# A change to a kernel

A Trainium2 kernel in raw Bass. Each change is traced through the code before it is run; then its result is given, and at the end why.

## The inputs

From the reference program:

~~~python
D_MODEL = 2048
BATCH = 1
SEQ = 256
DEPTH = 2
N_MIXERS = 2
N_RET_LAYERS = (DEPTH + 1) // 2
N_POOL_LAYERS = DEPTH // 2
EPS = 1e-6
N_RET_HEADS = 8
RET_QK_DIM = D_MODEL
RET_V_DIM = 2 * D_MODEL
RET_HEAD_QK = RET_QK_DIM // N_RET_HEADS
RET_HEAD_V = RET_V_DIM // N_RET_HEADS
RET_GATE_DIM = RET_V_DIM
RET_IN_COLS = 2 * RET_QK_DIM + RET_V_DIM + RET_GATE_DIM
RET_CHUNK = 128
ROPE_BASE = 10000.0
POOL_WIDTH = 2 * D_MODEL
POOL_WINDOWS = (2, 4, 8, 16)
POOL_GROUPS = len(POOL_WINDOWS)
POOL_GROUP_DIM = POOL_WIDTH // POOL_GROUPS
DEPTH_2 = 1
CHUNK = 64
PLE_DIM = 256
DN_HEADS = 16
DN_HEAD_DIM = 128
DN_WIDTH = DN_HEADS * DN_HEAD_DIM
SHORT_CONV = 4
CONV_CH = D_MODEL
CONV_KERNEL = 31
N_BRANCHES = 2
IN_SIZES = (3 * DN_WIDTH,
            DN_WIDTH,
            DN_HEADS,
            DN_HEADS,
            2 * CONV_CH,
            CONV_CH,
            N_BRANCHES * D_MODEL)
IN_COLS = sum(IN_SIZES)
_drawn_inputs = setup_inputs
def setup_inputs(seed=0):
    out = dict(first_inputs(seed))
    for name, value in second_inputs(seed + 1).items():
        if name != "x":
            out[name + "_2"] = value
    return out
def setup_inputs(seed=0):
    import zlib
    import numpy as np
    out = dict(_drawn_inputs(seed))
    spreads = {}
    factors = {'pool_b_grp': 8.0, 'b_gate_2': 8.0, 'b_dw_2': 3.751, 'ln_g_2': 2.978, 'ln_b_2': 8.0}
    for name, (base, spread) in spreads.items():
        noise = np.random.default_rng([zlib.crc32(name.encode()), seed]).standard_normal(out[name].shape)
        drawn = base * np.exp(spread * noise) if base else spread * noise
        out[name] = __import__('jax').numpy.asarray(drawn.astype(out[name].dtype))
    for name, factor in factors.items():
        out[name] = (out[name] * factor).astype(out[name].dtype)
    return out
~~~

## The kernel

This version passes the check below. Parts that the changes do not touch are left out, as marked.

~~~python
from contextlib import ExitStack
import concourse.bass as bass
import numpy as np
from concourse import mybir
F32 = mybir.dt.float32
F32R = mybir.dt.float32r
ALU = mybir.AluOpType
ACT = mybir.ActivationFunctionType
AX = mybir.AxisListType
P = 128
SEQ = 256
NT = SEQ // P
# ... lines 13 to 15 left out
QT = NB // P
# ... lines 17 to 33 left out
LV = 33
# ... lines 35 to 40 left out
D_PER, D_N = 4 * K16, 4
# ... lines 42 to 50 left out
G_AT = D_AT + D_PER * D_N
# ... lines 52 to 68 left out
T_N1, T_R, T_N2, T_P, T_N3, T_D, T_Y, T_X3 = 0, 4, 12, 16, 24, 28, 32, 36
M_N1, M_N2, M_FN, M_N3, M_POST, M_PLE = range(6)
def build(nc, dram):
    with ExitStack() as outer:
        sem_of = {}
        def sem(name):
            if name not in sem_of:
                sem_of[name] = outer.enter_context(nc.semaphore(name))
            return sem_of[name]
        def sb(stack, name, shape, dt=F32):
            return stack.enter_context(nc.sbuf_tensor(name, shape, dt))
        raw = sb(outer, "raw", [P, RING, KPC, NB])
        whi = sb(outer, "whi", [P, RING, KPC, NB], F32R)
        wlo = sb(outer, "wlo", [P, RING, KPC, NB], F32R)
        H = sb(outer, "H", [P, NT, DM])
        aH = sb(outer, "aH", [P, 16, SEQ], F32R)
        aL = sb(outer, "aL", [P, 16, SEQ], F32R)
        cols = sb(outer, "cols", [P, C_END])
        con = sb(outer, "con", [P, 4, P])
        ident, ones, upper, maskneg = (con[:, n, :] for n in range(4))
        part = sb(outer, "part", [P, 6, NT, 4])
        ssq = sb(outer, "ssq", [P, 6, NT])
        ms = sb(outer, "ms", [P, 6, NT])
# ... lines 92 to 98 stand in the diff
        with ExitStack() as s:
            XS = sb(s, "XS", [P, NT, DM])
        with ExitStack() as s:
            oH = sb(s, "oH", [P, 32, SEQ], F32R)
            oL = sb(s, "oL", [P, 32, SEQ], F32R)
            with ExitStack() as r:
                dmask = sb(r, "dmask", [P, RET_HEADS, 3 * P])
                rot = sb(r, "rot", [P, 2, NT, HALF])
                with ExitStack() as b:
                    sTL = sb(b, "sTL", [P, 3 * P], F32R)
                roped = sb(r, "roped", [P, NT, 2, 2, HALF])
                rt = sb(r, "rt", [P, 2, NT, 2, HALF])
                sT = rt[:].rearrange("p a t h n -> p (a t h n)")[:, 0:3 * P]
                qkT = sb(r, "qkT", [P, 2, 2, SEQ])
                vH = sb(r, "vH", [P, NT, NB], F32R)
                vL = sb(r, "vL", [P, NT, NB], F32R)
                zR = sb(r, "zR", [P, NT, NB])
                sTH = sb(r, "sTH", [P, 3 * P], F32R)
                oR = sb(r, "oR", [P, NT, NB])
                bst = sb(r, "bst", [P, NT, 6])
                mv = sb(r, "mv", [P, NT, 2])
                rvar = sb(r, "rvar", [P, NT])
                rrs = sb(r, "rrs", [P, NT])
# ... lines 122 to 135 left out
        with ExitStack() as s:
            oaH = sb(s, "oaH", [P, 16, SEQ], F32R)
            oaL = sb(s, "oaL", [P, 16, SEQ], F32R)
            with ExitStack() as r:
# ... lines 140 to 154 left out
                fold = sb(r, "fold", [P, 2 * DN_HEADS])
                cumT = sb(r, "cumT", [2 * DN_HEADS, P])
                xi = sb(r, "xi", [P, ROWS, BLK])
                xt = sb(r, "xt", [P, ROWS * BLK])
                with ExitStack() as b:
                    wbr = sb(b, "wbr", [P, 16, 32])
                    wbp = sb(b, "wbp", [P, 16, P], F32R)
                    bT = sb(b, "bT", [P, SEQ])
                    dtb = sb(b, "dtb", [P, DN_HEADS])
                    alog = sb(b, "alog", [P, DN_HEADS])
                    ea = sb(b, "ea", [P, DN_HEADS])
                    ad = sb(b, "ad", [P, NT, DN_HEADS])
                    sp1 = sb(b, "sp1", [P, NT, DN_HEADS])
                    sp2 = sb(b, "sp2", [P, NT, DN_HEADS])
                iU = sb(r, "iU", [P, NT, HG, P])
                vn = sb(r, "vn", [P, NT, HG, P])
                st = sb(r, "st", [P, HG, P])
                iT = sb(r, "iT", [P, NT, HG, P])
                ke = sb(r, "ke", [P, HG, P])
                sqn = sb(r, "sqn", [P, 2, NT, HG])
                se = sb(r, "se", [P, NT, HG])
                rse = sb(r, "rse", [P, NT, HG])
# ... lines 177 to 182 stand in the diff
            with ExitStack() as r:
                uT = sb(r, "uT", [P, 16, SEQ])
                zbT = sb(r, "zbT", [P, 16, SEQ])
                up = sb(r, "up", [P, QT, LONG - 1 + SEQ])
                wdw = sb(r, "wdw", [P, 16 * LONG])
                bg = sb(r, "bg", [P, NB])
                mx = sb(r, "mx", [P, NT, DM])
                sg = sb(r, "sg", [P, NT, NB])
                sg1 = sb(r, "sg1", [P, NT, NB])
                yl = sb(r, "yl", [P, QT, SEQ])
                yl2 = yl[:].rearrange("p (t x) n -> p t (x n)", t=NT)
                wl = sb(r, "wl", [P, QT * LONG])
                mean = sb(r, "mean", [P, SEQ])
                rln = sb(r, "rln", [P, SEQ])
                ln_tmp = (up[:].rearrange("p c n -> p (c n)")[:, 0:QT * SEQ], yl[:].rearrange("p c n -> p (c n)"))
            with ExitStack() as r:
                ubH = sb(r, "ubH", [P, 16, SEQ], F32R)
                ubL = sb(r, "ubL", [P, 16, SEQ], F32R)
            with ExitStack() as r:
                mo = sb(r, "mo", [P, NT, DM])
                eb = sb(r, "eb", [P, NT, DM])
                rpost = sb(r, "rpost", [P, DM])
# ... lines 205 to 213 left out
        block = outer.enter_context(nc.Block())
# ... lines 215 to 220 left out
        t_ps, t_hi, t_lo = sem("t_ps"), sem("t_hi"), sem("t_lo")
# ... lines 222 to 224 left out
        const_set = sem("const_set")
# ... lines 226 to 270 left out
        def _(sp):
# ... lines 272 to 289 left out
            def delta_dma(i, first):
                q = i * (D_PER // RING) + (D_AT // RING + 2)
                for j in range(D_PER):
# ... lines 293 to 312 left out
                            sp.dma_start(xn[r * BLK:(r + 1) * BLK],
                                         diag_in.rearrange("b m r c -> (b m) (r c)")).then_inc(xn_in, 16)
                    if j == LV - 4:
                        sp.wait_ge(inv_done, i + 1)
                        for r in range(P // BLK):
                            rows = diag_out.rearrange("b m (o r) c -> r (b m) o c", r=P // BLK)[r]
                            sp.dma_start(rows, xi[r * BLK:(r + 1) * BLK]).then_inc(scratch_out, 16)
                    if j == LV - 3:
                        sp.wait_ge(scratch_out, i * 128 + 144)
                        for b in range(P // BLK):
                            cut = slice(b * BLK, (b + 1) * BLK)
                            sp.dma_start(iU[cut].rearrange("p t h n -> p (t h) n")[:, :, cut],
                                         diag_out[b].rearrange("m r c -> r m c")).then_inc(u_in, 16)
            delta_dma(0, True)
            with sp.Fori(1, D_N) as i:
                delta_dma(i, False)
            with sp.Fori(G_AT // RING + 2, CHUNKS // RING) as i:
                for s in range(RING):
                    chunk(i, s)
            out = dram["out"].rearrange("(t p) n -> p t n", p=P)
            for u in range(4):
                sp.wait_ge(out_sb, NT * (u + 1))
                sp.dma_start(out[:, :, u * NB:(u + 1) * NB], eb[:, :, u * NB:(u + 1) * NB]).then_inc(stored, 16)
# ... lines 336 to 342 stand in the diff
            pool.wait_ge(hi_done, RING)
            pool.dma_start(rot[:], dram["rot"]).then_inc(rot_in, 16)
            pool.dma_start(dmask[:], dram["dmask"]).then_inc(rot_in, 16)
            def row_scale(use):
                pool.wait_ge(row_sum, use + 1)
                nc.gpsimd.tensor_scalar(ms[:, use], ssq[:, use], 1.0 / DM, EPS, ALU.mult, ALU.add).then_inc(row_ms, 1)
                pool.wait_ge(row_ms, use + 1)
                nc.gpsimd.tensor_tensor(rstd[:, use], ms[:, use], mhalf[:, 0:NT], ALU.pow).then_inc(row_rstd, 1)
            row_scale(M_N1)
            with pool.Fori(0, R_N) as i:
                pool.wait_ge(bst_done, i * (2 * NT) + 2 * NT)
                nc.gpsimd.tensor_tensor(rvar[:], mv[:, :, 1], epsilon[:, 0:NT], ALU.add).then_inc(rrs_done, 1)
                pool.wait_ge(rrs_done, i * 2 + 1)
                nc.gpsimd.tensor_tensor(rrs[:], rvar[:], mhalf[:, 0:NT], ALU.pow).then_inc(rrs_done, 1)
            pool.wait_ge(row_sq[M_N2], 8)
            pool.dma_start(pM[:], dram["pm"][0]).then_inc(pm_in, 16)
            row_scale(M_N2)
            def bias(i):
                pool.wait_ge(mix_hi, i * 4 + 4)
                pool.dma_start(pB[:], dram["pool_b"][i].to_broadcast([P, GDIM])).then_inc(pb_in, 16)
            bias(0)
            with pool.Fori(1, P_N) as i:
                pool.wait_ge(pb_used, i)
                pool.dma_start(pM[:], dram["pm"][i]).then_inc(pm_in, 16)
                bias(i)
            pool.wait_ge(t_ps, (T_P + 8) * 2)
# ... lines 369 to 383 left out
            pool.dma_start(alog[:], dram["a_log"].to_broadcast([P, DN_HEADS])).then_inc(ba_in, 16)
            pool.dma_start(wcv[:], dram["w_conv"]).then_inc(dn_in, 16)
            pool.dma_start(fold[:], dram["fold"]).then_inc(ba_in, 16)
            def eight(v):
                return v.rearrange("p t h -> p (t h)")
            def inverse(i):
                x = xn.rearrange("p (r c) -> p r c", c=BLK)
                pool.wait_ge(xn_in, i * 80 + 80)
                for n in range(BLK - 1):
                    rows, width = n // 4 + 1, BLK - 1 - n
                    at = i * (2 * BLK - 2) + 2 * n
                    if n:
                        pool.wait_ge(inv_t, at)
                    term = xt[:, 0:rows * width].rearrange("p (r c) -> p r c", c=width)
                    nc.gpsimd.tensor_tensor(term, xi[:, 0:rows, n:n + 1].to_broadcast([P, rows, width]),
                                            x[:, n:n + 1, n + 1:].to_broadcast([P, rows, width]),
                                            ALU.mult).then_inc(inv_t, 1)
                    pool.wait_ge(inv_t, at + 1)
                    ins = nc.gpsimd.tensor_tensor(xi[:, 0:rows, n + 1:], xi[:, 0:rows, n + 1:], term, ALU.add)
                    ins.then_inc(inv_t, 1)
                pool.wait_ge(inv_t, (i + 1) * (2 * BLK - 2))
                pool.sem_inc(inv_done, 1)
# ... lines 406 to 411 stand in the diff
                pool.wait_ge(en_sb, i * 4 + 1)
                nc.gpsimd.tensor_tensor(eight(gk[:]), eight(se[:]), half_up[:], ALU.pow).then_inc(gk_sb, 1)
                if i:
                    pool.wait_ge(rec_ps, (i - 1) * REC + VN1)
                nc.gpsimd.memset(iU[:], 0.0)
                inverse(i)
                pool.wait_ge(sqn_sb, i * 2 + 2)
                nc.gpsimd.tensor_scalar(eight(esq[:]), eight(sqn[:, 1]), EPS, P * EPS, ALU.add,
                                        ALU.mult).then_inc(esq_sb, 1)
            pool.wait_ge(tri_ps, D_N * TRI)
            pool.dma_start(wdw[:], dram["w_long"]).then_inc(g_in, 16)
            nc.gpsimd.memset(up[:, :, 0:LONG - 1], 0.0).then_inc(const_set, 1)
            pool.dma_start(bg[:], dram["b_gate"][0].to_broadcast([P, NB])).then_inc(bg_in, 16)
            out_scale(D_N - 1)
            with pool.Fori(1, 2 * G_N) as i:
                pool.wait_ge(gate_add, i)
                pool.dma_start(bg[:], dram["b_gate"][i].to_broadcast([P, NB])).then_inc(bg_in, 16)
            pool.wait_ge(t_ps, (T_Y + Y_N) * 2)
            pool.dma_start(pT[:], dram["pT"]).then_inc(tail_in, 16)
            pool.dma_start(rpost[:], dram["g_post"].to_broadcast([P, DM])).then_inc(tail_in, 16)
            pool.dma_start(rple[:], dram["g_ple"].to_broadcast([P, DM])).then_inc(tail_in, 16)
            row_scale(M_POST)
            row_scale(M_PLE)
        @block.scalar
        def _(act):
# ... lines 437 to 538 left out
            def group_tail(i, w):
                t_split_hi(i * 2 + (T_P + w), oH, i * 8 + 4 * w, lambda c: i * 8 + (C_PS + 4 * w + c))
# ... lines 541 to 573 left out
            def delta_late(i, n):
                if n == LV:
                    act.wait_ge(tri_ps, i * TRI + M1)
                    act.wait_ge(sqn_sb, i * 2 + 2)
                    nc.scalar.copy(even_blocks(flat(gm)), even_blocks(PS[:, 4:6])).then_inc(m1_sb, 1)
                if n == LV + 2:
                    act.wait_ge(tri_ps, i * TRI + M2)
                    nc.scalar.copy(low(gm), PS[:, 4:6].rearrange("p t (h n) -> p (t h) n", n=P)[:, :, 0:P // 2]
                                   ).then_inc(m1_sb, 1)
                    act.wait_ge(tri_ps, i * TRI + UP)
                    nc.scalar.copy(iU[:].rearrange("p t h n -> p (t h n)"), PS[:, 6:8].rearrange("p b n -> p (b n)")).then_inc(iu_sb, 1)
                if n == LV + 4:
                    act.wait_ge(rec_ps, i * REC + VN0)
                    nc.scalar.copy(vn[:, 0].rearrange("p h n -> p (h n)"), PS[:, 7]).then_inc(rec_sb, 1)
                if n == LV + 5:
                    act.wait_ge(rec_ps, i * REC + ST)
                    nc.scalar.copy(st.rearrange("p h n -> p (h n)"), PS[:, 4]).then_inc(rec_sb, 1)
                if n == LV + 6:
                    act.wait_ge(rec_ps, i * REC + R1)
                    for h in range(HG):
                        nc.scalar.activation(o[:, 1, h], heads(6)[:, 0, h], ACT.Copy,
                                             scale=scalar_of(ecum, i, 1, h)).then_inc(o1_sb, 1)
                    nc.scalar.copy(oD[:, 0], PS[:, 7]).then_inc(o1_sb, 1)
                if n == LV + 7:
                    act.wait_ge(rec_ps, i * REC + VN1)
                    nc.scalar.copy(vn[:, 1].rearrange("p h n -> p (h n)"), PS[:, 4]).then_inc(rec_sb, 1)
# ... lines 600 to 606 stand in the diff
                    w = wcv[:, bass.ds(i * (HG * TAPS) + ((1, 0, 2)[y] * 16 * TAPS + c * TAPS + TAPS - 1), 1)]
                    nc.scalar.activation(yD[:, c], half(2 * (y % 2), c), ACT.Copy, scale=w).then_inc(conv0_sb, 1)
            def delta(i, first):
                q = i * (D_PER // RING) + D_AT // RING
                for j in range(D_PER):
                    split_hi(q, j + RING)
                    if first and j in (1, 3):
                        norm3((j + 3) // 2)
                    if first and j == 4:
                        act.wait_ge(ba_in, 64)
                        for n in (0, 2, 3):
                            ins = nc.scalar.copy(wbp[:, :, n * 32:(n + 1) * 32], wbr[:])
                        ins.then_inc(small_hi, 1)
                        nc.scalar.activation(ea[:], alog[:], ACT.Exp).then_inc(ea_sb, 1)
                    if first and j == 6:
                        act.wait_ge(ba_ps, 1)
                        nc.scalar.copy(bT[:], PS[:, 4, 0:SEQ]).then_inc(cum_sb, 1)
                    delta_late(i, j)
                    if not first:
                        delta_late(i - 1, j + D_PER)
                    if j == 7:
                        if first:
                            act.wait_ge(dn_in, 16)
                        done(act, q, j)
                        conv_first(i, 0)
                        if first:
                            decays()
                    if first and j == 10:
                        act.wait_ge(ba_ps, 3)
                        nc.scalar.copy(cum[:].rearrange("p t h -> p (t h)"), PS[:, 4, 0:NT * DN_HEADS]).then_inc(cum_sb, 1)
                        nc.scalar.copy(cumT[:], PS[0:2 * DN_HEADS, 4, P:2 * P]).then_inc(cum_sb, 1)
                        act.wait_ge(cum_sb, 3)
                        nc.scalar.activation(ecum[:], cum[:], ACT.Exp).then_inc(cum_sb, 1)
                    if j == (11 if first else 8):
                        act.wait_ge(dt_sub, i + 1)
                        nc.scalar.activation(dT[:], dT[:], ACT.Exp).then_inc(dt_sb, 1)
                    if j in (10, 20, 27):
                        y = (j - 9) // 9
                        act.wait_ge(conv_tap, i * 36 + 12 * (y + 1))
                        nc.scalar.activation(kqv[:, y], yD[:], ACT.Silu).then_inc(kqv_sb, 1)
# ... lines 647 to 653 stand in the diff
                        act.wait_ge(q_ps, i + 1)
                        nc.scalar.activation(gm[:].rearrange("p t h n -> p t (h n)"), PS[:, 4:6], ACT.Square).then_inc(sq_sb, 1)
                done(act, q, D_PER - 1)
                nc.scalar.activation(zD[:], PS[:, 2:4], ACT.Silu).then_inc(zd_sb, 1)
            delta(0, True)
            with act.Fori(1, D_N) as i:
                delta(i, False)
            def gated(i, first):
                q = i * (G_PER // RING) + G_AT // RING
                for j in range(G_PER):
                    split_hi(q, j + RING)
                    if first:
                        delta_late(D_N - 1, j + D_PER)
                    if j == 15:
                        done(act, q, j)
                        nc.scalar.activation(sg[:], PS[:, 2:4], ACT.Sigmoid).then_inc(sgb_sb, 1)
                    if j == 23:
                        done(act, q, j)
                        nc.scalar.activation(zbT[:, bass.ds(i * QT, QT)].rearrange("p c n -> p (c n)"),
                                             PS[:, 4:6].rearrange("p b n -> p (b n)"), ACT.Silu).then_inc(zb_sb, 1)
                    if j == 31:
                        act.wait_ge(gate_add, i + 1)
# ... lines 676 to 748 left out
        def _(dve):
# ... lines 750 to 753 left out
            def t_split_lo(use, hi, lo, kt, scale, bank=6):
                for c in range(QT):
# ... lines 756 to 758 left out
                    if scale is None:
                        nc.vector.tensor_tensor(to, half(bank, c), h, ALU.subtract).then_inc(t_lo, 1)
                    else:
                        nc.vector.scalar_tensor_tensor(out=to, in0=half(bank, c), scalar=cols[:, bass.ds(scale(c), 1)],
                                                       in1=h, op0=ALU.mult, op1=ALU.subtract).then_inc(t_lo, 1)
# ... lines 764 to 858 left out
            def group_tail(i, w):
                t_split_lo(i * 2 + (T_P + w), oH, oL, i * 8 + 4 * w, lambda c: i * 8 + (C_PS + 4 * w + c))
            def group(i, first):
                q = i * (P_PER // RING) + P_AT // RING
                for j in range(P_PER):
# ... lines 864 to 884 left out
                    if j in (35, 39):
# ... lines 886 to 889 left out
                        dve.wait_ge(t_ps, i * 4 + (T_P + w) * 2)
# ... lines 891 to 962 left out
            def delta_late(i, n):
                if n == LV - 1:
# ... lines 965 to 967 left out
                if n == LV + 1:
# ... lines 969 to 973 left out
                    ins.then_inc(tu_sb, 1)
                if n == LV + 3:
                    dve.wait_ge(tri_ps, i * TRI + FIN)
                    up, right = slice(0, P // 2), slice(P // 2, P)
                    nc.vector.tensor_copy(iU[up].rearrange("p t h n -> p (t h) n")[:, :, right],
                                          PS[up, 4:6].rearrange("p t (h n) -> p (t h) n", n=P)[:, :, right]
                                          ).then_inc(fin_sb, 1)
                if n == LV + 6:
                    dve.wait_ge(rec_ps, i * REC + R1)
                    for h in range(HG):
                        ins = nc.vector.scalar_tensor_tensor(out=vb[:, 1, h], in0=heads(4)[:, 1, h],
                                                             scalar=scalar_of(necum, i, 1, h), in1=vb[:, 1, h],
                                                             op0=ALU.mult, op1=ALU.add)
                    ins.then_inc(vb1_sb, 1)
                if n == LV + 8:
                    dve.wait_ge(rec_ps, i * REC + O1)
                    dve.wait_ge(o1_sb, i * (HG + 1) + (HG + 1))
                    nc.vector.tensor_tensor(oD[:, 1], PS[:, 5], oD[:, 1], ALU.add).then_inc(o1s_sb, 1)
                if n == LV + 9:
                    dve.wait_ge(osq_sb, i + 1)
                    nc.vector.tensor_reduce(oms[:, 0], qk[:], AX.X, ALU.add).then_inc(omean_sb, 1)
                    dve.wait_ge(omean_sb, i * 2 + 1)
# ... lines 996 to 1002 stand in the diff
                        for h in range(HG):
# ... lines 1004 to 1010 stand in the diff
                for c in range(HG):
                    src = half(2 * (y % 2), c)
                    w = wcv[:, bass.ds(i * (HG * TAPS) + (at + c * TAPS + TAPS - 1 - k), 1)]
                    if k == 1:
                        dve.wait_ge(conv0_sb, i * 12 + (4 * y + c // 2 * 2 + 2))
                    else:
                        dve.wait_ge(conv_tap, i * 36 + (12 * y + HG * (k - 2) + c + 1))
                    nc.vector.scalar_tensor_tensor(out=yD[:, c, k:], in0=src[:, 0:SEQ - k], scalar=w, in1=yD[:, c, k:],
                                                   op0=ALU.mult, op1=ALU.add).then_inc(conv_tap, 1)
            def norms(i, n):
                dve.wait_ge(sq_sb, i * 2 + (n + 1))
                nc.vector.tensor_reduce(sqn[:, n], gm[:], AX.X, ALU.add).then_inc(sqn_sb, 1)
            def key_scales(i):
                dve.wait_ge(sqn_sb, i * 2 + 1)
                nc.vector.tensor_scalar(se[:], sqn[:, 0], EPS, None, ALU.add).then_inc(en_sb, 1)
                dve.wait_ge(en_sb, i * 4 + 1)
                nc.vector.reciprocal(rse[:], se[:]).then_inc(en_sb, 1)
                dve.wait_ge(en_sb, i * 4 + 2)
                group = beta[:, :, bass.ds(i * HG, HG)]
                nc.vector.tensor_tensor(en[:, 0], rse[:], group, ALU.mult).then_inc(en_sb, 1)
                nc.vector.scalar_tensor_tensor(out=en[:, 1], in0=rse[:], scalar=-1.0, in1=group, op0=ALU.mult,
                                               op1=ALU.mult).then_inc(en_sb, 1)
# ... lines 1033 to 1039 left out
            def delta(i, first):
                q = i * (D_PER // RING) + D_AT // RING
                for j in range(D_PER):
# ... lines 1043 to 1051 left out
                        nc.vector.tensor_tensor(wbp[:, :, 32:64], wbr[:], wbp[:, :, 0:32].bitcast(F32),
                                                ALU.subtract).then_inc(small_lo, 1)
                    delta_late(i, j)
                    if not first:
                        delta_late(i - 1, j + D_PER)
                    if first and j == 11:
                        dve.wait_ge(ba_ps, 4)
                        log_decays(i, heads(6))
                    if not first and j == 6:
                        dve.wait_ge(dt_in, i * (16 * NT))
                        log_decays(i, dT)
                    if j == 7:
                        if first:
                            bias_decays()
                        done(dve, q, j)
                        if first:
                            for k in range(1, TAPS):
                                conv(i, 0, k)
                            decays()
                    if not first and 7 <= j <= 9:
                        conv(i, 0, j - 6)
                    if j in (15, 23):
                        done(dve, q, j)
# ... lines 1075 to 1084 stand in the diff
                        dve.wait_ge(a_ps, i + 1)
                        for t in range(NT):
                            for h in range(HG):
                                ins = nc.vector.scalar_tensor_tensor(out=aT[:, t, h], in0=heads(4)[:, t, h],
# ... lines 1089 to 1095 stand in the diff
                        ins.then_inc(ke_sb, 1)
                    if 15 <= j <= 17:
                        conv(i, 1, j - 14)
                    if j == 21:
                        norms(i, 1)
                        dve.wait_ge(qk_ps, i + 1)
                        for t in range(NT):
                            for h in range(HG):
                                ins = nc.vector.scalar_tensor_tensor(out=qk[:, t, h], in0=heads(6)[:, t, h],
                                                                     scalar=en[:, 0, t, h:h + 1], in1=dT[:, t, h],
                                                                     op0=ALU.mult, op1=ALU.mult)
                        ins.then_inc(qk_sb, 1)
                    if 23 <= j <= 25:
                        conv(i, 2, j - 22)
                    if j == 28:
                        dve.wait_ge(v_ps, i + 1)
                        dve.wait_ge(gk_sb, i + 1)
                        for t in range(NT):
                            for h in range(HG):
                                ins = nc.vector.tensor_scalar(vb[:, t, h], heads(6)[:, t, h], gk[:, t, h:h + 1], None, ALU.mult)
                        ins.then_inc(vb_sb, 1)
            delta(0, True)
            with dve.Fori(1, D_N) as i:
# ... lines 1119 to 1127 left out
                        continue
                    dve.wait_ge(long_tap[c], i * LONG + k)
                    to = yl[:, c] if k < LONG - 1 else uT[:, bass.ds(i * QT + c, 1)].rearrange("p a n -> p (a n)")
                    nc.vector.scalar_tensor_tensor(out=to, in0=up[:, c, k:k + SEQ], scalar=w, in1=yl[:, c],
                                                   op0=ALU.mult, op1=ALU.add).then_inc(long_tap[c], 1)
            OWN = 20
            def gated(i, first):
                q = i * (G_PER // RING) + G_AT // RING
                k = OWN
                for j in range(2 * K16):
                    split_lo(q, j + RING)
                    if first:
                        delta_late(D_N - 1, j + D_PER)
                    while not first and k < LONG and (k - OWN) * 14 < (j + 1) * (LONG - OWN):
                        tap(i - 1, k)
                        k += 1
                done(dve, q, 2 * K16 - 1)
                dve.wait_ge(sgb_sb, i + 1)
                if not first:
                    dve.wait_ge(long_tap[QT - 1], i * LONG)
                nc.vector.tensor_tensor(up[:, :, LONG - 1:], PS[:, 0:2].rearrange("p b (c n) -> p (b c) n", c=2),
                                        sg[:].rearrange("p t (x n) -> p (t x) n", x=2), ALU.mult).then_inc(g_read, 1)
# ... lines 1150 to 1156 stand in the diff
                    split_lo(q, j + RING)
                    if j == 31:
                        done(dve, q, j)
                        add_bias(0, sg, i)
                        dve.sem_inc(g_read, 1)
                    while k < OWN and k * (G_PER - 2 * K16) < (j - 2 * K16 + 1) * OWN:
                        tap(i, k)
                        k += 1
                done(dve, q, G_PER - 1)
                dve.wait_ge(ga_sb, i + 1)
                nc.vector.tensor_tensor(mx[:, :, bass.ds(i * NB, NB)], PS[:, 2:4], sg[:], ALU.mult).then_inc(g_read, 1)
            gated(0, True)
            with dve.Fori(1, G_N) as i:
                gated(i, False)
            def join(b, bank, gate):
                dve.wait_ge(gb_sb, b + 1)
                dve.wait_ge(t_ps, b * 2 + T_Y * 2)
                nc.vector.tensor_tensor(yl2, PS[:, bank:bank + 2], gate[:], ALU.mult).then_inc(yt_sb, 1)
                dve.wait_ge(yt_sb, b + 1)
                nc.vector.tensor_tensor(yl2, yl2, mx[:, :, bass.ds(b * NB, NB)], ALU.add).then_inc(ym_sb, 1)
            def branch_tail(b):
                t_split_lo(b + T_Y, oaH, oaL, b * QT, None, 2 * b)
# ... lines 1179 to 1288 left out
        def _(pe):
# ... lines 1290 to 1321 left out
            def spread(use, u, src, ready, value):
                pe.wait_ge(ready, value)
                if use + u > 1:
                    pe.wait_ge(t_lo, (use + u - (1 if u else 0)) * QT)
# ... lines 1326 to 1333 left out
            def head(i, first):
                q = i * (R_PER // RING) + R_AT // RING
                for j in range(R_PER):
                    if first and j in (0, 2, 4, 6):
                        if j in (2, 4):
                            spread(T_N1, j // 2 + 1, H, x_in[j // 2 + 1], 16)
                        pe.wait_ge(t_lo, (T_N1 + j // 2 + 1) * QT)
# ... lines 1341 to 1343 left out
                    if j == 11:
                        pe.wait_ge(rope_done, i * 2 + 2)
                        if first:
                            pe.wait_ge(t_lo, T_R * QT)
                        else:
                            pe.wait_ge(t_lo, i * QT + T_R * QT)
# ... lines 1350 to 1373 left out
            for b in range(4):
                q = (RO_AT + b * K32) // RING
                pe.wait_ge(h_out, b + 1)
                for j in range(K32):
                    if b == 0 and j == K32 - 2:
                        pe.wait_ge(t_lo, (T_R + R_N) * QT)
# ... lines 1380 to 1382 left out
                    if b and j == 2:
                        pe.wait_ge(h_out, 2 + b)
                        pe.wait_ge(t_lo, (T_N2 + b - 1) * QT)
                        transpose_tiles(quarter(H, b - 1))
            def group(i, first):
                q = i * (P_PER // RING) + P_AT // RING
                for j in range(4 * K16):
# ... lines 1390 to 1392 left out
                    if first and j == 6:
                        pe.wait_ge(t_lo, (T_N2 + 4) * QT)
                    chunk_a(q, j, (j % K16) * KPC, aH, aL, 2 * (b % 2), j % K16 == K16 - 1)
                    if j == 1:
                        if first:
                            pe.wait_ge(h_out, 2 + 4)
                            pe.wait_ge(t_lo, (T_N2 + 3) * QT)
# ... lines 1400 to 1421 left out
            def group_tail(i, w):
                pe.wait_ge(mz_sb, i * 2 + (w + 1))
                pe.wait_ge(t_lo, i * (2 * QT) + (T_P + w) * QT)
# ... lines 1425 to 1428 left out
            for b in range(4):
                q = (PO_AT + b * K32) // RING
                pe.wait_ge(h_out, 4 + b + 1)
                for j in range(K32):
                    if b == 0 and j == K32 - 2:
                        pe.wait_ge(t_lo, (T_P + 8) * QT)
# ... lines 1435 to 1452 left out
            def delta_late(i, n):
                low, right = slice(0, P // 2), slice(P // 2, P)
                if n == LV:
# ... lines 1456 to 1463 left out
                if n == LV + 1:
# ... lines 1465 to 1471 left out
                if n == LV + 2:
                    pe.wait_ge(tu_sb, i + 1)
                    by_head(4, lambda t, h: aT[:, t, h], lambda t, h: iT[:, t, h, low], width=P // 2).then_inc(tri_ps, 1)
                    pe.wait_ge(vb_sb, i + 1)
                    turn(6, lambda t, h: iT[:, t, h]).then_inc(tri_ps, 1)
                if n == LV + 3:
                    pe.wait_ge(m1_sb, i * 2 + 2)
                    pe.wait_ge(iu_sb, i + 1)
                    by_head(4, lambda t, h: gm[:, t, h, low], lambda t, h: iU[:, t, h, right], rows=low, at=P // 2,
                            width=P // 2).then_inc(tri_ps, 1)
                if n == LV + 4:
                    pe.wait_ge(fin_sb, i + 1)
                    by_head(7, lambda t, h: iU[:, t, h], lambda t, h: vb[:, t, h], [0]).then_inc(rec_ps, 1)
                if n == LV + 5:
                    pe.wait_ge(rec_sb, i * 3 + 1)
                    by_head(4, lambda t, h: ke[:, h], lambda t, h: vn[:, t, h], [0]).then_inc(rec_ps, 1)
                if n == LV + 6:
                    pe.wait_ge(rec_sb, i * 3 + 2)
                    by_head(5, lambda t, h: kqv[:, 0, h, t * P:(t + 1) * P], lambda t, h: st[:, h], [1])
                    by_head(6, lambda t, h: kqv[:, 1, h, t * P:(t + 1) * P], lambda t, h: st[:, h], [1])
                    by_head(7, lambda t, h: qk[:, t, h], lambda t, h: vn[:, t, h], [0]).then_inc(rec_ps, 1)
                if n == LV + 7:
                    pe.wait_ge(vb1_sb, i + 1)
                    by_head(4, lambda t, h: iU[:, t, h], lambda t, h: vb[:, t, h], [1]).then_inc(rec_ps, 1)
# ... lines 1496 to 1502 stand in the diff
                q = i * (D_PER // RING) + D_AT // RING
                for j in range(D_PER):
                    b = j // K16
                    if j == 0 and not first:
                        pe.wait_ge(conv_tap, i * 36)
                    if j == K16 and not first:
                        pe.wait_ge(zd_sb, i)
                    if j == 2 * K16 or j == 3 * K16:
                        pe.wait_ge(conv_tap, i * 36 + 12 * (b - 1))
                    if first and j in (0, 2, 4, 6):
                        if j in (2, 4):
                            norm3(j // 2 + 1)
                        pe.wait_ge(t_lo, (T_N3 + j // 2 + 1) * QT)
                    if b < 3:
                        chunk_b(q, j, (j % K16) * KPC, 2 * (b % 2), j % K16 == K16 - 1)
# ... lines 1518 to 1524 stand in the diff
                        for k in range(16):
                            mm(PS[:, 4, 0:SEQ], wbp[:, k], aH[:, k], start=k == 0, stop=False)
                            ins = mm(PS[:, 4, 0:SEQ], wbp[:, k], aL[:, k], start=False, stop=k == 15)
                        ins.then_inc(ba_ps, 1)
                    if first and j == 7:
                        pe.wait_ge(cum_sb, 1)
                        for t in range(NT):
                            ins = mm(PS[:, 5, t * 32:(t + 1) * 32], bT[:, t * P:(t + 1) * P], fold[:], start=t == 0, stop=True,
                                     skip_group_check=True)
                        ins.then_inc(ba_ps, 1)
                    if first and j == 10:
                        pe.wait_ge(gl_sb, 1)
                        for t in range(NT):
                            mm(PS[:, 4, t * DN_HEADS:(t + 1) * DN_HEADS], upper, gl[:, t], start=t == 0, stop=True,
                               skip_group_check=True)
                        mm(PS[0:2 * DN_HEADS, 4, P:2 * P], gl[:].rearrange("p t h -> p (t h)"), upper, start=False, stop=True,
                           skip_group_check=True).then_inc(ba_ps, 1)
                    if first and j == 11:
                        pe.wait_ge(cum_sb, 3)
                        for t in range(NT):
                            for h in range(HG):
                                n = t * DN_HEADS + h
                                pick = con[0:2 * DN_HEADS, 0, n:n + 1].to_broadcast([2 * DN_HEADS, P])
# ... lines 1548 to 1554 stand in the diff
                        else:
                            pe.wait_ge(o1_sb, i * (HG + 1))
                            pe.wait_ge(o1s_sb, i)
# ... lines 1558 to 1564 stand in the diff
                        pe.wait_ge(kqv_sb, i * 3 + 2)
                        pe.wait_ge(a_sb, i + 1)
                        if first:
                            pe.wait_ge(ke_sb, 2)
                        else:
                            pe.wait_ge(t_lo, i * QT + T_D * QT)
                        turn(4, lambda t, h: kqv[:, 1, h, t * P:(t + 1) * P]).then_inc(q_ps, 1)
                        by_head(6, lambda t, h: kqv[:, 0, h, t * P:(t + 1) * P],
                                lambda t, h: kqv[:, 1, h, t * P:(t + 1) * P]).then_inc(qk_ps, 1)
                    if j == 28:
                        pe.wait_ge(kqv_sb, i * 3 + 3)
                        pe.wait_ge(qk_sb, i + 1)
                        turn(6, lambda t, h: kqv[:, 2, h, t * P:(t + 1) * P]).then_inc(v_ps, 1)
            delta(0, True)
            with pe.Fori(1, D_N) as i:
                delta(i, False)
            def gated(i, first):
                q = i * (G_PER // RING) + G_AT // RING
                for j in range(G_PER):
                    b, k, last = j // K16, (j % K16) * KPC, j % K16 == K16 - 1
                    if k == 0:
                        if b < 2:
                            pe.wait_ge(g_read, i * 3 + (2 + b))
# ... lines 1588 to 1593 left out
                        if b == 3:
                            pe.wait_ge(g_read, i * 3 + 4)
                            if first:
                                pe.wait_ge(t_lo, (T_D + D_N) * QT)
# ... lines 1598 to 1603 left out
                    if first:
                        delta_late(D_N - 1, j + D_PER)
# ... lines 1606 to 1644 left out
            for b in range(4):
                q = (O_AT + b * K16) // RING
                if b < 2:
                    pe.wait_ge(t_lo, (T_Y + b + 1) * QT)
                else:
                    pe.wait_ge(row_sq[M_POST], NT * (b - 1))
                for j in range(K16):
                    if b == 0 and j == K16 - 2:
                        pe.wait_ge(t_lo, (T_Y + Y_N) * QT)
# ... lines 1654 to 1667 left out
            for b in range(4):
# ... lines 1669 to 1673 left out
                for j in range(K16):
                    if b == 0 and j in (0, 2, 4, 6):
                        if j in (2, 4):
                            norm_x3(j // 2 + 1)
                        pe.wait_ge(t_lo, (T_X3 + j // 2 + 1) * QT)
# ... lines 1679 to 1773 left out
~~~

## The check

Each version is built for the chip and then run in the instruction-level simulator with its race detector on. The run must end, and the outputs must be finite and agree with the reference within bounds. A version can fail by a data race, a semaphore race, a deadlock, NaN or inf, wrong values, a read of memory that it has not written, or a refusal by the build. The simulator fills memory that was never written with NaN and refuses most reads of bytes that still belong to an earlier tile.

## Change 1, to the kernel above

~~~diff
--- before.py
+++ after.py
@@ -92,7 +92,6 @@
         rstd = sb(outer, "rstd", [P, 6, NT])
         both = sb(outer, "both", [P, NT])
         mhalf = sb(outer, "mhalf", [P, 16])
-        half_up = sb(outer, "half_up", [P, 8])
         epsilon = sb(outer, "epsilon", [P, 16])
         carrier = sb(outer, "carrier", [P, 1])
         PS = outer.enter_context(nc.psum_tensor("PS", [P, 8, NB], F32))
@@ -177,6 +176,7 @@
                 en = sb(r, "en", [P, 2, NT, HG])
                 ed = sb(r, "ed", [P, HG])
                 gk = sb(r, "gk", [P, NT, HG])
+                half_up = sb(r, "half_up", [P, 8])
                 esq = sb(r, "esq", [P, NT, HG])
                 oms = sb(r, "oms", [P, 3, NT, HG])
             xn = iT[:].rearrange("p t h n -> p (t h n)")
@@ -336,7 +336,6 @@
             sp.wait_ge(stored, 4 * 16)
         @block.gpsimd
         def _(pool):
-            nc.gpsimd.memset(half_up[:], 0.5)
             nc.gpsimd.memset(mhalf[:], -0.5).then_inc(const_set, 1)
             nc.gpsimd.memset(epsilon[:], EPS).then_inc(const_set, 1)
             pool.wait_ge(const_set, 2)
@@ -406,6 +405,9 @@
             def out_scale(i):
                 pool.wait_ge(omean_sb, i * 2 + 2)
                 nc.gpsimd.tensor_tensor(eight(oms[:, 2]), eight(oms[:, 1]), mhalf[:, 0:8], ALU.pow).then_inc(ors_sb, 1)
+            pool.wait_ge(t_lo, (T_P + 8) * QT)
+            nc.gpsimd.memset(half_up[:], 0.5).then_inc(const_set, 1)
+            pool.wait_ge(const_set, 3)
             for i in range(D_N):
                 if i:
                     out_scale(i - 1)
@@ -600,7 +602,7 @@
                 if n == LV + 9:
                     act.wait_ge(o1s_sb, i + 1)
                     nc.scalar.activation(qk[:].rearrange("p t h n -> p t (h n)"), oD[:], ACT.Square).then_inc(osq_sb, 1)
-                if n == LV + 13:
+                if n == LV + 14:
                     t_split_hi(i + T_D, oaH, i * QT, lambda c: C_DN)
             def conv_first(i, y):
                 for c in range(HG):
@@ -647,7 +649,7 @@
                     if j in (15, 23):
                         done(act, q, j)
                         conv_first(i, j // 8)
-                    if j == (12 if first else 11):
+                    if j == 12:
                         act.wait_ge(k_ps, i + 1)
                         nc.scalar.activation(gm[:].rearrange("p t h n -> p t (h n)"), PS[:, 6:8], ACT.Square).then_inc(sq_sb, 1)
                     if j == 21:
@@ -996,7 +998,7 @@
                     dve.wait_ge(esq_sb, i + 1)
                     nc.vector.scalar_tensor_tensor(out=oms[:, 1], in0=oms[:, 0], scalar=1.0 / P, in1=esq[:], op0=ALU.mult,
                                                    op1=ALU.add).then_inc(omean_sb, 1)
-                if n == LV + 11:
+                if n == LV + 12:
                     dve.wait_ge(ors_sb, i + 1)
                     dve.wait_ge(zd_sb, i + 1)
                     for t in range(NT):
@@ -1004,7 +1006,7 @@
                             ins = nc.vector.scalar_tensor_tensor(out=o[:, t, h], in0=o[:, t, h], scalar=oms[:, 2, t, h:h + 1],
                                                                  in1=zD[:, t, h * P:(h + 1) * P], op0=ALU.mult, op1=ALU.mult)
                     ins.then_inc(od_sb, 1)
-                if n == LV + 13:
+                if n == LV + 14:
                     t_split_lo(i + T_D, oaH, oaL, i * QT, lambda c: C_DN)
             def conv(i, y, k):
                 at = (1, 0, 2)[y] * 16 * TAPS
@@ -1075,10 +1077,10 @@
                     if first and j == 14:
                         dve.wait_ge(cum_sb, 4)
                         nc.vector.tensor_scalar(necum[:], ecum[:], -1.0, None, ALU.mult)
-                    if j == (12 if first else 11):
+                    if j == 12:
                         norms(i, 0)
                         key_scales(i)
-                    if j == (13 if first else 12):
+                    if j == 13:
                         dve.wait_ge(dt_sb, i + 1)
                         dve.wait_ge(en_sb, i * 4 + 4)
                         nc.vector.tensor_tensor(ed[:], en[:, 0, 0], dT[:, 0, :, P - 1], ALU.mult).then_inc(ke_sb, 1)
@@ -1089,7 +1091,7 @@
                                                                      scalar=en[:, 1, t, h:h + 1], in1=dT[:, t, h],
                                                                      op0=ALU.mult, op1=ALU.mult)
                         ins.then_inc(a_sb, 1)
-                    if j == 13:
+                    if j == 14:
                         dve.wait_ge(ke_sb, i * 2 + 1)
                         for h in range(HG):
                             ins = nc.vector.tensor_scalar(ke[:, h], heads(6)[:, 0, h], ed[:, h:h + 1], None, ALU.mult)
@@ -1150,7 +1152,7 @@
                 dve.wait_ge(g_in, 16)
                 nc.vector.tensor_copy(wl[:], wdw[:, bass.ds(i * (QT * LONG), QT * LONG)]).then_inc(wl_set, 1)
                 dve.wait_ge(g_read, i * 3 + 4)
-                dve.wait_ge(const_set, 3)
+                dve.wait_ge(const_set, 4)
                 dve.wait_ge(wl_set, i + 1)
                 k = 0
                 for j in range(2 * K16, G_PER):
@@ -1496,7 +1498,7 @@
                 if n == LV + 8:
                     pe.wait_ge(rec_sb, i * 3 + 3)
                     by_head(5, lambda t, h: qk[:, t, h], lambda t, h: vn[:, t, h], [1]).then_inc(rec_ps, 1)
-                if n == LV + 13:
+                if n == LV + 14:
                     pe.wait_ge(od_sb, i + 1)
                     transpose_tiles(oD)
             def delta(i, first):
@@ -1518,7 +1520,7 @@
                     else:
                         chunk_a(q, j, (j % K16) * KPC, aH, aL, 2 * (b % 2), j % K16 == K16 - 1)
                     delta_late(i, j)
-                    if not first and j + D_PER < LV + 13:
+                    if not first and j + D_PER < LV + 14:
                         delta_late(i - 1, j + D_PER)
                     if first and j == 6:
                         pe.wait_ge(small_lo, 1)
@@ -1548,7 +1550,7 @@
                                 ins = mm(PS[:, 6 + t, h * P:(h + 1) * P], pick, cumT[:], start=h == 0, stop=True,
                                          skip_group_check=True)
                         ins.then_inc(ba_ps, 1)
-                    if j == (12 if first else 11):
+                    if j == 12:
                         pe.wait_ge(kqv_sb, i * 3 + 1)
                         if first:
                             pe.wait_ge(dt_sub, 1)
@@ -1558,7 +1560,7 @@
                         turn(6, lambda t, h: kqv[:, 0, h, t * P:(t + 1) * P]).then_inc(k_ps, 1)
                         by_head(4, lambda t, h: kqv[:, 0, h, t * P:(t + 1) * P],
                                 lambda t, h: kqv[:, 0, h, t * P:(t + 1) * P]).then_inc(a_ps, 1)
-                    if not first and j + D_PER == LV + 13:
+                    if not first and j + D_PER == LV + 14:
                         pe.wait_ge(ke_sb, i * 2 + 2)
                         delta_late(i - 1, j + D_PER)
                     if j == 21:
~~~

### Trace

1. Hunks in order.
 - Scope: `half_up` [P, 8] leaves the outer stack and enters the delta scope `r`, between `gk` and `esq`. `esq` and `oms` follow it.
 - Pool start: `memset(half_up, 0.5)` is removed there. It returns after `out_scale` is defined, behind `wait_ge(t_lo, (T_P + 8) * QT)`, with an increment of `const_set` and `wait_ge(const_set, 3)`.
 - Transposes of `oD` and both splits (banks 6, 7): `LV + 13` to `LV + 14`, on Act, DVE and PE, with the two PE conditions.
 - Scaling of `o` by `oms[:, 2]` and `zD`: `LV + 11` to `LV + 12`.
 - Later trips: key Gram, Square and `norms(i, 0)` move from j = 11 to 12; `aT` and `ed` from 12 to 13.
 - `ke`: j = 13 to 14 on every trip.
 - DVE in `gated`: `const_set` 3 becomes 4.

2. Constants. `done(..)` at j = 7, 15, 23 fits K16 = 8, so D_PER = 32. NB is 512, since `PS` is [P, 8, NB] with 2 KiB banks, so QT = 4. HG = 4. LV = 33.

3. What lay at the new `half_up` bytes? In scope `s`, `oaH` and `oaL` take 32,768 B. Ahead of `half_up` in `r`, `iU`, `vn`, `st`, `iT`, `ke` add 4096+4096+2048+4096+2048 = 16,384 B. `kqv` (three parts of 4x256 fp32) adds 12,288 B and `yD` 4,096 B; their allocation lines are left out. That already gives 65,536 B, the end of `oH` plus `oL` in the earlier scope, and `zD`, `oD`, `gm`, `aT`, `qk`, `dT` and `vb` are also used. If those are their own tensors, `half_up` is past `oH/oL`, which the output projection still reads. The old tenants are then retention and pool-group buffers.

4. Are those dead at the memset? The wait is for t_lo >= 24 * 4 = 96, the last low split of the last pool group. Each low split follows its high split on Act, which follows the PE transpose, which waits `mz_sb`. All group work on the three engines precedes the last `t_lo` increment. The semaphore orders Pool behind it.

5. Does the branch scope `b` overlap `half_up`? Its tensors total 2048+8192+1024+64*3+128*3 = 11,840 B. They start where `iU` starts, and `iU` to `iT` alone cover 14,336 B. `half_up` lies beyond.

6. Can the new Pool wait hang? PE itself waits for `t_lo, (T_P + 8) * QT` in the output projection, so 96 is reached without the delta loop. Pool's earlier loads of `alog`, `wcv` and `fold` are issued before the wait. Nothing printed before 96 needs a later Pool instruction.

7. `const_set` counts. `mhalf` 1, `epsilon` 2, Pool waits 2; `half_up` 3, Pool waits 3; `up` 4. DVE needs the pad of `up`, hence 4. Only one order of increments exists. A further waiter for 3 in the left-out lines cannot be seen. The one printed reader of `half_up` is the `gk` pow on Pool, behind the wait for 3. The memset and pow are legal SBUF operations for GpSimd.

8. Offsets. The outer stack shrinks 32 B, so buffers before `half_up` move down 32 B in all later scopes, while `esq` and `oms` stay in place. Against the gated scope they are 32 B further on. Early writes there are `up`, `wdw` and `bg`, which end near 32,768+4,576+1,984+2,048 = 41,376 B of its `r`. The same list as in step 3 puts `oms` far above that. `sg` on Act is written only after step 11's split. Space does not grow.

9. Steady trip, i = 1, j = 12: PE waits kqv_sb 4, from Act j = 10, then writes `k` to banks 6:8 and the Gram to 4:6. Act squares at j = 12, and DVE runs `norms` and `key_scales` at j = 12. At j = 13 DVE first takes `delta_late(0, 45)`, waiting ors_sb 1 and zd_sb 1. `ors_sb` comes from `out_scale(0)`, which needs omean_sb 2, produced at n = 42, j = 10. Pool has trip 0's work to end first, which needs only trip 0's `sqn_sb`. No cycle. DVE then computes `ed` and `aT` (waits en_sb 8), and at j = 14 `ke`, giving ke_sb 4.

10. Transposes at j = 15. The PE condition `j + D_PER < 47` covers j up to 14; equality is j = 15, after the j = 12 block, waiting ke_sb 4. That wait covers the last reader of banks 6:8: Square precedes `norms`, which precedes `ke` on DVE. `od_sb` 1 came at j = 13. No trip skips or doubles the call. Act and DVE at j = 15 split before `done(.., 15)` and their convolution step, and PE reaches the transposes after chunk 15, needing nothing those later steps produce. At j = 21 PE waits t_lo (T_D + 1) * QT before writing banks 6:7 again. Trip 3 is the same with 12, 8 and (T_D + 3) * QT.

11. Last trip's tail, in `gated(0, True)`: n = 47 is j = 15. DVE's first loop is `range(2 * K16)`, j up to 15, so the low split is just inside it. PE's `delta_late` runs at every j of `gated`, and Act's likewise. Then `t_lo` reaches (T_D + 4) * QT, which PE needs only at b = 3, j = 24. Act writes `sg` at j = 15 after its high splits, which waited for the transposes, and those waited for `od_sb`; old `oms`, `zD` and `oD` readers are finished. DVE writes `up` after its own split. Banks 2:4 hold chunk block 1, apart from 6:7.

12. First trip: the Gram stays at j = 12, `aT` at 13, only `ke` moves to 14. `necum` at j = 14 has its own wait cum_sb 4. PE at j = 21 waits ke_sb 2. No loop arises.

13. Old values against later writes. `gm` is overwritten at j = 12; its reader in n = 36 ran at j = 4. `aT` at j = 13 follows its reader at j = 3. `oD` is next written at n = 39, j = 7 of the next trip, behind t_lo waits on PE at j = 21. `zD` is rewritten at j = 31, after its j = 13 read. `esq` for trip i is written after sqn_sb 2i + 2, from DVE j = 21, past its read at j = 10.

14. The SP lines that wait for `aT` are left out (293 to 312). Trip 0 already produced `aT` at j = 13, so the new slot is one the first trip uses. SP runs 2*RING chunks ahead, and the printed scratch store is at j = 29, so no printed line shows a stall.

15. Weighing. No printed line yields a fault. The riskiest access is the late memset of `half_up` on bytes of the pool-group scope; it is closed by `pool.wait_ge(t_lo, (T_P + 8) * QT)`, and its reader by `pool.wait_ge(const_set, 3)`. The next riskiest, the transposes over `k` in banks 6:7, is closed by `pe.wait_ge(ke_sb, i * 2 + 2)`. What remains is left-out allocation and SP lines. The forecast is that the version passes.

Verdict before the run: it passes the check (chance of passing: 86 in 100).

### Result

The version passed the check. It also gave the right result on a Trainium2 chip.

## Why change 1 passed

A near version deadlocked:

~~~text
DeadlockException: Deadlock detected!
simulate(): machine quiescent with 18 timeline(s) still parked — deadlock:
  core 0 I-14183: parked on SemWait { wait: SyncWait { sync_type: semaphore, id: 115, ant_name: Some("t_lo"), wait_mode: sem_ge_imm, wait_value: Some(128), wait_reg: None }, receive_overhead_ns: 12 }
  core 0 I-17231: parked on SemWait { wait: SyncWait { sync_type: semaphore, id: 111, ant_name: Some("lo_done"), wait_mode: sem_ge_reg, wait_value: None, wait_reg: Some("SP_tmp_547") }, receive_overhead_ns: 0 }
[cut]
~~~

From that version to this one:

~~~diff
--- before.py
+++ after.py
@@ -603,5 +603,5 @@
                     act.wait_ge(o1s_sb, i + 1)
                     nc.scalar.activation(qk[:].rearrange("p t h n -> p t (h n)"), oD[:], ACT.Square).then_inc(osq_sb, 1)
-                if n == LV + 15:
+                if n == LV + 14:
                     t_split_hi(i + T_D, oaH, i * QT, lambda c: C_DN)
             def conv_first(i, y):
@@ -1007,5 +1007,5 @@
                                                                  in1=zD[:, t, h * P:(h + 1) * P], op0=ALU.mult, op1=ALU.mult)
                     ins.then_inc(od_sb, 1)
-                if n == LV + 15:
+                if n == LV + 14:
                     t_split_lo(i + T_D, oaH, oaL, i * QT, lambda c: C_DN)
             def conv(i, y, k):
@@ -1499,5 +1499,5 @@
                     pe.wait_ge(rec_sb, i * 3 + 3)
                     by_head(5, lambda t, h: qk[:, t, h], lambda t, h: vn[:, t, h], [1]).then_inc(rec_ps, 1)
-                if n == LV + 15:
+                if n == LV + 14:
                     pe.wait_ge(od_sb, i + 1)
                     transpose_tiles(oD)
@@ -1521,5 +1521,5 @@
                         chunk_a(q, j, (j % K16) * KPC, aH, aL, 2 * (b % 2), j % K16 == K16 - 1)
                     delta_late(i, j)
-                    if not first and j + D_PER < LV + 15:
+                    if not first and j + D_PER < LV + 14:
                         delta_late(i - 1, j + D_PER)
                     if first and j == 6:
@@ -1561,5 +1561,5 @@
                         by_head(4, lambda t, h: kqv[:, 0, h, t * P:(t + 1) * P],
                                 lambda t, h: kqv[:, 0, h, t * P:(t + 1) * P]).then_inc(a_ps, 1)
-                    if not first and j + D_PER == LV + 15:
+                    if not first and j + D_PER == LV + 14:
                         pe.wait_ge(ke_sb, i * 2 + 2)
                         delta_late(i - 1, j + D_PER)
~~~

The easiest break is the last trip's tail, which `gated(0, True)` runs. DVE calls `delta_late(D_N - 1, j + D_PER)` only inside `for j in range(2 * K16)`. With K16 = 8 and D_PER = 32, that reaches n = 32 to 47. LV + 14 = 47 is therefore the last slot in which DVE still issues `t_split_lo(i + T_D, oaH, oaL, ...)`. The second DVE loop, `for j in range(2 * K16, G_PER)`, has no `delta_late` call.

In the near version the split stood at LV + 15 = 48, gated j = 16. DVE never issued it for trip 3. The three earlier trips still reach n = 48 at j = 16 of the next delta trip, so `t_lo` stops at (28 + 3) * 4 = 124. PE's `pe.wait_ge(t_lo, (T_D + D_N) * QT)` needs (28 + 4) * 4 = 128, the immediate value printed in the message. The `lo_done` park on an SP register is likely downstream, through the chunk ring.

The rule comes from the code: a wait needs increments that are actually emitted. In the delta trips, PE's transposes at 47 also stay behind `pe.wait_ge(ke_sb, i * 2 + 2)`, after the last DVE reader of the keys in banks 6:8. `half_up` is guarded by `t_lo` 96 and `const_set` 3.

The trace in hindsight. Step 11 decided it: "j up to 15, so the low split is just inside it", which the near run's missing `t_lo` 128 bears out.

Step 10 errs in "Trip 3 is the same with 12, 8": 8 is right for `ke_sb`, but none of the waits named in steps 9 and 10 takes 12. At i = 3 `kqv_sb` at j = 12 waits for 10 and `en_sb` for 16.

Step 9 errs in "which needs only trip 0's `sqn_sb`": Pool's trip 0 also waits for `en_sb` 1 and, in `inverse(0)`, for `xn_in` 80 from SP.

Step 8 says "The same list as in step 3 puts `oms` far above that". The bytes summed there give only 32,768 within `r`, below 41,376; the rest depends on left-out allocations.

Steps 3 and 14 also rested on left-out lines. The pass settles both placement doubts and the SP stall doubt for this build.

To carry over. When a deferred pipeline step moves to a later slot, check on every engine that the loop draining the last trip still reaches that slot, and recount the semaphore total its waiter needs.
